# A change to a kernel

A Trainium2 kernel in raw Bass. Each change is traced through the code before it is run; then its result is given, and at the end why.

## The inputs

From the reference program:

~~~python
D_MODEL = 1024
BATCH = 1
SEQ = 512
DEPTH = 2
CHUNK = 64
MIX_WIDTH = D_MODEL
ATT_HEADS = 8
ATT_HEAD_DIM = 64
ATT_WIDTH = ATT_HEADS * ATT_HEAD_DIM
LEFT_CHUNKS = 8
BAND = (LEFT_CHUNKS + 1) * CHUNK
REL_CLIP = 256
RET_HEADS = 4
RET_HEAD_DIM = 128
RET_WIDTH = RET_HEADS * RET_HEAD_DIM
SPLIT_WIDTHS = (ATT_WIDTH, ATT_WIDTH, ATT_WIDTH, ATT_WIDTH,
                RET_WIDTH, RET_WIDTH, RET_WIDTH, RET_WIDTH)
IN_WIDTH = sum(SPLIT_WIDTHS)
EPS = 1e-6
ROPE_BASE = 10000.0
NEG_INF = -1e30
DEPTH_2 = 1
D_MIX = D_MODEL
N_MIXERS = 4
GROUP_W = D_MIX // N_MIXERS
HEAD_DIM = 64
N_HEADS_GROUP = GROUP_W // HEAD_DIM
QK_SCALE = HEAD_DIM ** -0.5
POOL_WINDOWS = (2, 4, 8, 16)
POOL_CH = GROUP_W // len(POOL_WINDOWS)
MAX_WINDOW = 16
RWKV_DECAY_LORA = 64
RWKV_A_LORA = 64
RWKV_GATE_LORA = 128
RWKV_COLS = 3 * GROUP_W + RWKV_DECAY_LORA + RWKV_A_LORA + RWKV_GATE_LORA
RWKV_GN_EPS = 64e-5
GLA_GATE_LORA = 16
GLA_GATE_TAU = 16.0
GLA_COLS = 4 * GROUP_W + GLA_GATE_LORA
def setup_inputs(seed=0):
    out = dict(first_inputs(seed))
    for name, value in second_inputs(seed + 1).items():
        if name != "x":
            out[name + "_2"] = value
    return out
def setup_inputs(seed=0):
    import zlib
    import numpy as np
    out = dict(_drawn_inputs(seed))
    spreads = {}
    factors = {'rel_bias': 6.771,
     'pool_b_2': 8.0,
     'rwkv_w2_2': 2.879,
     'rwkv_k_k_2': 15.825,
     'rwkv_ln_w_2': 2.683,
     'rwkv_ln_b_2': 29.314}
    for name, (base, spread) in spreads.items():
        noise = np.random.default_rng([zlib.crc32(name.encode()), seed]).standard_normal(out[name].shape)
        drawn = base * np.exp(spread * noise) if base else spread * noise
        out[name] = __import__('jax').numpy.asarray(drawn.astype(out[name].dtype))
    for name, factor in factors.items():
        out[name] = (out[name] * factor).astype(out[name].dtype)
    return out
~~~

## The kernel

This version passes the check below. Parts that the changes do not touch are left out, as marked.

~~~python
import itertools
import math
from contextlib import ExitStack
import concourse.bass as bass
import numpy as np
from concourse import mybir
F32 = mybir.dt.float32
F32R = mybir.dt.float32r
I32 = mybir.dt.int32
ALU = mybir.AluOpType
ACT = mybir.ActivationFunctionType
AX_X = mybir.AxisListType.X
P = 128
# ... lines 14 to 32 left out
ORDER = (32, 16, 8, 4, 2, 1, 64, 128, 256)
# ... lines 34 to 59 left out
MIXER = {"same_head": (0, 128), "before": (128, 64), "upto": (192, 64), "pairs": (256, 7 * 128),
# ... lines 61 to 72 left out
    SHARED_BY.update((_name, _sem) for _name in _names.split(","))
# ... lines 74 to 76 left out
        self.sems, self.count, self.at, self.bank = {}, {}, {}, {}
# ... lines 78 to 86 left out
    def of(self, name, *key):
        if self.known is None:
            return self.sem(name), 1
        name, value = self.known[(name, *key)]
        return self.sem(name), value
# ... lines 92 to 104 left out
    def wait_ge(self, sem, value):
        if value > self.seen.get(sem.name, 0):
            self.seen[sem.name] = value
            self.e.wait_ge(sem, value)
# ... lines 109 to 133 left out
        self.nc, self.names, self.at, self.end = nc, names, -(-at // 32) * 32, end
    def room(self, name, *shape, dt=F32):
        self.names[name] = self.names.get(name, 0) + 1
        size = -(-int(np.prod(shape)) * 4 // 32) * 32
# ... lines 138 to 142 left out
class Memory:
# ... lines 144 to 171 left out
        self.banks = [ctx.enter_context(nc.psum_tensor(f"bank{i}", [P, 512], F32)) for i in range(BANKS)]
# ... lines 173 to 175 left out
        for norm, at in ((FFN_NORM[0], self.gates_at), (FFN_NORM[1], self.scores_at)):
# ... lines 177 to 214 left out
    def mixers(self, region, rotary_at, xg_at, phase_at, end):
# ... lines 216 to 238 left out
        m.near = r.room("near", 4, TT * P)
# ... lines 240 to 278 left out
        at, n = COLS[name]
# ... lines 280 to 283 left out
        at = COLS[name][0] + i
        return self.cols[rows, at:at + 1]
    def table(self, name):
        at, n = MIXER[name]
        return self.mix.mixer[:, at:at + n]
    def pairs(self, m):
        n = LEVELS.index(m)
        return self.table("pairs")[:, n * P:(n + 1) * P]
    def chunk_pairs(self, m):
        n = LEVELS.index(m) - 1
        return self.table("chunk_pairs")[:, n * CHUNK:(n + 1) * CHUNK]
    def pair_mask(self, m, n_tiles):
        v = halves(self.pairs(m), m, True)
# ... lines 297 to 313 left out
def halves(ap, m, right, dims="p (n c) -> p n c"):
    v = ap.rearrange(dims, c=2 * m) if "t" not in dims else ap.rearrange(dims, t=TT, c=2 * m)
    at = slice(m, 2 * m) if right else slice(0, m)
    return v[:, :, at] if len(v.shape) == 3 else v[:, :, :, at]
# ... lines 318 to 338 left out
def tensor_engine(e, s, mem, units):
    p, of, bank = Engine(e, s), s.of, s.bank
    banks, x = mem.banks, mem.x
    emptied, held, turn, used = [None] * BANKS, set(), [0], [0]
    def take(key, freed_by):
        i = turn[0] % BANKS
        while i in held:
            turn[0] += 1
            i = turn[0] % BANKS
        turn[0] += 1
        if emptied[i]:
            p.wait_ge(*of(*emptied[i]))
        bank[key], emptied[i] = i, freed_by
        return i
    def again(old, key, freed_by):
        i = bank[old]
        p.wait_ge(*of(*emptied[i]))
        bank[key], emptied[i] = i, freed_by
        held.discard(i)
        return i
    def group(out, pairs, *signal):
        for n, (lhsT, rhs) in enumerate(pairs):
            made = e.matmul(out, lhsT, rhs, start=n == 0, stop=n == len(pairs) - 1)
# ... lines 362 to 377 left out
    def feature_major(key, freed_by, n_units, k_tiles, rhs, made):
        i, k = take(key, freed_by), 0
# ... lines 380 to 391 left out
    def feature_pair(outs, k_tiles, rhs, made):
        two = [(key, take(key, freed_by), next_unit()) for key, freed_by in outs]
        for k in range(k_tiles):
            p.wait_ge(*of(*made(k)))
            for key, i, (n, high, low) in two:
# ... lines 397 to 400 left out
    def feature_steps(key, freed_by, k_tiles, rhs, made):
        i = take(key, freed_by)
# ... lines 403 to 459 left out
        for k, (made, squares) in enumerate(sums):
# ... lines 461 to 491 left out
    def layer(n):
        m = mem.layers[n]
        p.mark("TensorE at", "layer", n)
        def projected(name, f, *freed_by):
            feature_major((name, n, f), freed_by, 1, KT, xg, xg_low(n))
# ... lines 497 to 538 left out
        def filler():
            for name, f in [("qk", f) for f in QK_ORDER[2:]] + [("ag", f) for f in range(4)]:
                freed_by = "qk landed" if name == "qk" else "ag scaled"
                yield from feature_steps((name, n, f), (freed_by, n, f), KT, xg, xg_low(n))
# ... lines 543 to 597 left out
        for _ in filling:
            pass
        out = {}
        for step, (g, half, pair) in enumerate(OUT_STEPS):
            two = (4 * g + 2 * pair, 4 * g + 2 * pair + 1)
            if step == 3:
                held.difference_update(last_banks)
            if half:
                out.update((f, take(("out", n, f), ("out added", n, f))) for f in two)
                held.update(out[f] for f in two)
            i_unit, high, low = next_unit()
            for f in two:
                for key in range(4):
                    c = blk((f % 2) * 4 + key)
                    p.wait_ge(*(of("ret low", n, TT - 1) if half else of("att low", n, key)))
                    last = three_passes(banks[out[f]][:, :], (high[:, c], low[:, c]), m.y(4 * half + key),
                                        half == 1 and key == 0, half == 0 and key == 3)
                if f % 2:
                    last.then_inc(*p.up("weights used", i_unit))
                    if not half:
                        p.mark("out", n, f)
                elif not half:
                    last.then_inc(*p.up("out", n, f))
            if not half:
                held.difference_update(out[f] for f in two)
    def feed_forward(w):
        m, n = mem.ffn[w], FFN_NORM[w]
        p.mark("TensorE at", "ffn", w)
        order = [(what, f) for f in range(FT) for what in ("gate", "up")]
        def project(what, f):
            feature_major((what, w, f), (what + " scaled", w, f), 1, KT, xg, xg_low(n))
        first = 0 if n == MID_NORM else 2
        if first:
            feature_pair([((what, w, f), (what + " scaled", w, f)) for what, f in order[:2]], KT, xg, xg_low(n))
        for what, f in order[first:AHEAD]:
            project(what, f)
        (mid_sums() if n == MID_NORM else rms_sums(n))
        project(*order[AHEAD])
        (mid_spread() if n == MID_NORM else rms_spread(n))
        for what, f in order[AHEAD + 1:]:
            project(what, f)
        p.mark("xg read", n)
        output_product(n, 3, FT, lambda k: (m.h_high[:, k, :], m.h_low[:, k, :]),
                       lambda k: ("h low", w, k))
    def keep_busy(n):
        i = take(("unread", turn[0]), None)
        for _ in range(n):
            e.matmul(banks[i][:, :], mem.ones, mem.inv_rms, start=True, stop=True)
    def warm():
        i = take(("unread", turn[0]), None)
        p.wait_ge(*of("unread ones"))
        for _ in range(6):
            e.matmul(banks[i][:, :], mem.ones, mem.cos, start=True, stop=True)
    def mixers():
        m, n = mem.mix, MIX_NORM
        p.mark("TensorE at", "mixers")
        def projected(name, f, *freed_by):
            feature_major((name, f), freed_by, 1, KT, xg, xg_low(n))
        projected("pool in", 0, "pool in landed", 0)
        projected("pool in", 1, "pool in landed", 1)
        rms_norm(n)
        def pool_outputs():
            for f in range(2):
                for r in (slice(0, 64), slice(64, 128)):
                    i = take(("pool out", f, r.start), ("y pool", f, r.start))
                    p.wait_ge(*of("pooled"))
                    group(banks[i][r, :], [(m.pool_w[r, f, :], m.window[r, f, :])], "pool out", f, r.start)
        def linear_attention(name, fill):
            q2, k2, c2, v2 = m.operands[name]
            fill(0)
            p.wait_ge(*of("decay summed", name, 1))
            for two in HEAD_PAIRS:
                out = [take(("near", name, h), ("near", name, h)) for h in two]
                for t in range(TT):
                    for h, i in zip(two, out):
                        r, g = head_tile(h)
                        made = e.matmul(banks[i][:, blk(t)], k2[r, g, blk(t)], q2[r, g, blk(t)], start=True, stop=True)
                        if t == TT - 1:
                            made.then_inc(*p.up("near product", name, h))
            def scores(n):
# ... lines 678 to 690 stand in the diff
                    for two in HEAD_PAIRS:
                        out = [take(("pairs", name, n, h), ("far", name, n, h)) for h in two]
                        for k in range(2):
                            for h, i in zip(two, out):
                                r, g = head_tile(h)
                                if size == 128:
                                    made = e.matmul(banks[i][:, blk(k)], x2[r, g, blk(2 * k)], x2[r, g, blk(2 * k + 1)],
                                                    start=True, stop=True)
                                else:
                                    made = e.matmul(banks[i][:, k * 256:(k + 1) * 256], x2[r, g, blk(k)],
                                                    x2[r, g, 256:512], start=True, stop=True)
                                if k:
                                    made.then_inc(*p.up("pairs", name, n, h))
                p.mark("factors read", name, n)
            for n in range(len(ORDER)):
                if n + 1 < len(ORDER):
                    fill(n + 1)
                if name == "gla" and n == len(ORDER) - 1:
                    fill(len(ORDER))
                    keep_busy(2)
                scores(n)
            if name == "hgrn":
                fill(len(ORDER))
            last = len(ORDER) - 1
# ... lines 715 to 720 stand in the diff
                    for h in HEADS:
                        v_cols = slice(h * 64, (h + 1) * 64)
                        products = [(m.near[:, near_slot(h), blk(t)], v2[:, t, v_cols])]
                        if t % 2:
                            products.append((m.far[:, h, blk(t // 2)], v2[:, t - 1, v_cols]))
                        if t >= 2:
                            for key in range(2):
                                at = 256 + key * 256 + (t - 2) * P
                                products.append((m.far[:, h, at:at + P], v2[:, key, v_cols]))
                        at = (t % 2) * G + h * 64
                        group(banks[i][:, at:at + 64], products, "mixed", name, half)
        for f in range(2):
            projected("hgrn q", f, "hgrn q landed", f)
            projected("hgrn k", f, "hgrn k landed", f)
        p.wait_ge(s.loads("mixer tables"), 16 * 6)
        def gla_steps():
            i = take(("gla a",), ("gla a landed",))
            p.wait_ge(*of("gla weights"))
            for k in range(KT):
                r = slice(k % 4 * 32, k % 4 * 32 + 32)
                made = e.matmul(banks[i][r, :], m.gla_w[:, k, :], x[:, k, :], start=k < 4, stop=k >= 4)
            made.then_inc(*p.up("gla a"))
            for f in range(2):
                projected("gla q", f, "gla q landed", f)
                yield
                if f == 0:
                    for part in range(2):
                        i = take(("gla gate", part), ("gla sized", part))
                        p.wait_ge(*of("gla a landed"))
                        group(banks[i][:, :], [(m.gla_w2[:, blk(part)], m.ga)], "gla gate", part)
                projected("gla k", f, "gla k landed", f)
                yield
        values_h, others, values_g = token_major("v", "hgrn", 1, n), gla_steps(), token_major("v", "gla", 1, n)
        def fill_hgrn(n):
            if n == 0:
                next(values_h)
                next(values_h)
                pool_outputs()
            else:
                next(values_h if n < 3 else others if n < 7 else values_g)
        linear_attention("hgrn", fill_hgrn)
        def rwkv_steps():
            for f in range(8):
                projected("rwkv", f, "rwkv landed", f)
                yield
        def operand_steps():
            for f in range(2):
                for what, r in (("sigma", slice(0, 64)), ("a gate", slice(64, 128))):
                    i = take((what, f), (what, f))
                    p.wait_ge(*of("rwkv tanh"))
                    group(banks[i][:, :], [(m.lora[r, 0, blk(f)], m.mixed[r, 6, :])], what + " in", f)
            i = take(("key norm",), ("key floored",))
            p.wait_ge(*of("key squares"))
            for t in range(TT):
                for f in range(2):
                    at = 4 * t + 2 * f
                    group(banks[i][:, at:at + 2], [(m.key_sq[:, f, blk(t)], mem.table("same_head")[:, 0:P:64])], "key norm")
            yield
            yield
            for f in range(2):
                i = take(("key turned", f), ("key scaled", f))
                p.wait_ge(*of("key spread"))
                transposes(i, [flat(m.key_sq)[:, blk(2 * t + f)] for t in range(TT)], "key turned", f)
            yield
            for half in range(2):
                i = take(("gate out", half), ("g tok", half))
                p.wait_ge(*of("rwkv sigmoid"))
                for j in range(2):
                    group(banks[i][:, j * G:(j + 1) * G], [(m.mixed[:, 7, blk(2 * half + j)], m.lora[:, 1, :])],
                          "gate out", half)
            yield
        projections, operand_prep = rwkv_steps(), operand_steps()
        def fill_gla(n):
            if n < 2:
                if n == 0:
                    next(values_g)
                next(projections)
            elif n < 6:
                next(projections)
                if n in (2, 4):
# ... lines 801 to 812 left out
    def inverse(m):
        operand_of = {"AT": "kkE", "X": "kkE", "A_ak": "kI", "M_rk": "rE", "M_rb": "rE"}
        def gram(what, two, left, right):
            out = [take((what, h), {"AT": ("XT made", 2, h), "X": ("X made", 2, h)}.get(what, (what, h))) for h in two]
            p.wait_ge(*of(operand_of[what]))
            for t in range(TT):
                for c in (0, 1):
                    for h, i in zip(two, out):
# ... lines 821 to 826 left out
        def per_chunk(key, freed_by, left, right, out):
            i = take(key, freed_by)
# ... lines 829 to 848 left out
        for two in HEAD_PAIRS:
            gram("AT", two, m.bI, m.kkE)
            if not two[0]:
                bonus_sums(0)
                bonus_sums(1)
            gram("X", two, m.kkE, m.bI)
            if not two[0]:
                bonus_sums(2)
                bonus_sums(3)
            for t in two:
                turn_operands(t)
        held.discard(bonus)
        def side_products():
            for two in HEAD_PAIRS:
                gram("A_ak", two, m.kI, m.kkE)
                yield
                for h in two:
# ... lines 866 to 871 left out
                gram("M_rk", two, m.kI, m.rE)
                yield
                gram("M_rb", two, m.bI, m.rE)
                yield
        side = side_products()
        for size in (2, 4, 8, 16, 32):
            half_of = lambda ap, right, size=size: lambda t, c: halves(ap[rows_of(c), in_chunk(t)], size, right)
# ... lines 879 to 904 left out
        for two in HEAD_PAIRS:
            for h in two:
# ... lines 907 to 909 left out
            f = two[0] // 2
            out = [take(("W2T product", f, c), ("W2T", 2 * f + c)) for c in (0, 1)]
            for t in range(TT):
                for h in two:
# ... lines 914 to 1017 left out
def vector_engine(e, s, mem, units):
    v, of, x = Engine(e, s), s.of, mem.x
    done, used = [0], [0]
    def bank(*key):
        return mem.banks[s.bank[key]]
# ... lines 1023 to 1289 left out
        use()
    def feed_forward(w):
        m, n = mem.ffn[w], FFN_NORM[w]
        fence("ffn", w)
        use()
        if n == MID_NORM:
            for f in range(1, KT):
                weigh_square(f)
                if f in (3, 5):
                    use()
            use()
            mid_norm()
        else:
            use(AHEAD - 1)
            rms_norm(n)
        use()
        for f in range(FT):
            b = f % 2
            use(units_at(f))
            if n == MID_NORM and 1 <= f <= KT:
                layers_normed(f - 1)
            v.wait_ge(*of("gate", w, f))
            v.wait_ge(*of("rms ready", n))
            tt(m.gate[:, b, :], bank("gate", w, f)[:, :], mem.inv_rms, ALU.mult, "gate scaled", w, f)
            v.wait_ge(*of("up", w, f))
            tt(m.up[:, b, :], bank("up", w, f)[:, :], mem.inv_rms, ALU.mult, "up scaled", w, f)
            if f == 0:
                use()
            v.wait_ge(*of("silu", w, f))
            tt(m.up[:, b, :], m.gate[:, b, :], m.up[:, b, :], ALU.mult, "gated", w, f)
            v.wait_ge(*of("h high", w, f))
            tt(m.h_low[:, f, :], m.up[:, b, :], m.h_high[:, f, :].bitcast(F32), ALU.subtract, "h low", w, f)
        output_product(n, 3, 0.5)
    def mixers():
        m, n, small = mem.mix, MIX_NORM, mem.small
        fence("mixers")
        use(2)
        rms_norm(n)
        memset(m.p_in[:, :, 0:m.pad], 0.0, *STEP)
        tt(small[:, 168:170], mem.columns("pool_b"), mem.columns("pool_scale"), ALU.mult, "pool shift")
        v.wait_ge(*of("rms ready", n))
        for f in range(2):
            v.wait_ge(*of("pool in", f))
            tt(m.p_in[:, f, m.pad:], bank("pool in", f)[:, :], mem.inv_rms, ALU.mult, "pool in landed", f)
        def linear_attention(name, fill, mix):
            q2, k2, c2, v2 = m.operands[name]
            y = m.y_tok[name]
            for f in range(2):
                scan(c2[:, f, :], c2[:, f, :], "decay summed", name, f)
            def sides(n):
                return [halves(flat(ap), ORDER[n], side) for ap in (c2, m.E2[n % 2]) for side in (False, True)]
            def logs(n):
                size = ORDER[n]
                cl, cr, el, er = sides(n)
                nb = SEQ // size
                if size > 64:
                    right = halves(flat(c2), size // 2, True)
                    last = halves(flat(c2), size // 2, False)[:, :, size // 2 - 1:size // 2]
                    v.wait_ge(*of("exp factor", name, n - 1))
                    tt(right, right, last.to_broadcast([P, 2 * nb, size // 2]), ALU.add, *STEP)
                border = cl[:, :, size - 1:size].to_broadcast([P, nb, size])
                if n >= 2:
                    v.wait_ge(*of("factors read", name, n - 2))
                elif name == "gla":
                    v.wait_ge(*of("factors read", "hgrn", len(ORDER) - 1 - n))
                if size < 64:
                    tt(el, border, cl, ALU.subtract, *STEP)
                    tt(er, cr, border, ALU.subtract, "log factor", name, n)
                else:
                    tt(el, border, cl, ALU.subtract, "log factor", name, n)
            def factors(n):
                exps, k_and_q = by_halves(flat(m.E2[n % 2]), flat(k2), flat(q2), ORDER[n])
                v.wait_ge(*of("exp factor", name, n))
                tt(exps, exps, k_and_q, ALU.mult, "factors", name, n)
            logs(0)
            fill(0)
            factors(0)
            for h in HEADS:
                v.wait_ge(*of("near product", name, h))
                tt(tiles(m.near[:, near_slot(h), :]), tiles(bank("near", name, h)[:, :]), over_tiles(mem.ident), ALU.mult,
# ... lines 1370 to 1376 stand in the diff
                    near = flat(m.near[:, 2 * k:2 * k + 2, :]).rearrange("p (t n c) -> p t n c", t=2 * TT, c=2 * size)
                    v.wait_ge(*of("pairs", name, n, k))
                    v.wait_ge(*v.before())
                    e.copy_predicated(near[:, :, :, size:], mem.pair_mask(size, 2 * TT).bitcast(I32),
                                      data).then_inc(*v.up("pairs taken", name, n, k))
            for n in range(len(ORDER)):
                mix(n)
                if n + 1 < len(ORDER):
# ... lines 1385 to 1391 stand in the diff
                    fill(n + 1)
            fill(len(ORDER))
            mix(len(ORDER))
            def finish():
                squares = groups_of(flat(k2 if name == "hgrn" else mem.square), G)
                v.wait_ge(*of("mixed landed", name, 1))
                tt(squares, y, y, ALU.mult, *STEP)
                width = G if name == "hgrn" else 64
                n_norms = TT * G // width
                ms = small[:, 128:128 + n_norms]
                split = lambda ap: ap.rearrange("p t (h d) -> p (t h) d", d=width)
                reduce(ms, split(squares), "mean square", name)
                yield
                v.wait_ge(*of("root", name))
                recip(ms, ms, *STEP)
                tt(split(y), split(y), ms.unsqueeze(2).to_broadcast([P, n_norms, width]), ALU.mult, *STEP)
                v.wait_ge(*of("gate bent", name))
                tt(y, y, v2[:, :, G:], ALU.mult, "y made", name)
                yield
            return finish
        def value_steps(name):
            for u in range(KT // 2):
                use()
                yield
        lb, e_lb, keep_lb = small[:, 160:162], small[:, 162:164], small[:, 164:166]
        logits = mem.cols[:, COLS["lb_logits"][0]:COLS["lb_logits"][0] + 2]
        tt(e_lb, logits, logits, ALU.subtract, "lb centred")
        v.wait_ge(*of("lb raised"))
        recip(lb, e_lb, *STEP)
        tt(e_lb, e_lb, lb, ALU.mult, *STEP)
        tt(lb, e_lb, e_lb, ALU.subtract, *STEP)
        ts(keep_lb, lb, -1.0, 1.0, ALU.mult, ALU.add, *STEP)
        q2, k2, c2, _ = m.operands["hgrn"]
        low = m.E2[0]
        for f in range(2):
            use()
            v.wait_ge(*of("hgrn q", f))
            tt(q2[:, f, :], bank("hgrn q", f)[:, :], mem.inv_rms, ALU.mult, "hgrn q landed", f)
            use()
            v.wait_ge(*of("hgrn k", f))
            tt(k2[:, f, :], bank("hgrn k", f)[:, :], mem.inv_rms, ALU.mult, "hgrn k landed", f)
            v.wait_ge(*of("hgrn silu", f))
            v.wait_ge(*of("hgrn sigmoid", f))
            ts(c2[:, f, :], c2[:, f, :], keep_lb[:, f:f + 1], lb[:, f:f + 1], ALU.mult, ALU.add, *STEP)
            ts(k2[:, f, :], c2[:, f, :], -1.0, 1.0, ALU.mult, ALU.add, *STEP)
            ts(low[:, f, :], c2[:, f, :], 2.0 ** -60, None, ALU.max, ALU.bypass, *STEP)
            ts(c2[:, f, :], c2[:, f, :], 1e-30, 2.0 ** -60, ALU.max, ALU.min, "forget", f)
        v.wait_ge(s.loads("mixer tables"), 16 * 6)
        v.wait_ge(*of("hgrn logs"))
        tt(c2, c2, low, ALU.add, *STEP)
        def gla_steps():
            q2, k2, c2, v2 = m.operands["gla"]
            v.wait_ge(*of("gla a"))
            tt(m.ga, bank("gla a")[:, :], mem.inv_rms, ALU.mult, "gla a landed")
            for f in range(2):
                use()
                v.wait_ge(*of("gla q", f))
                stt(q2[:, f, :], bank("gla q", f)[:, :], 0.125, mem.inv_rms, ALU.mult, ALU.mult, "gla q landed", f)
                yield
                if f == 0:
                    for part in range(2):
                        v.wait_ge(*of("gla gate", part))
                        ts(c2[:, part, :], bank("gla gate", part)[:, :], mem.col("gla_b", part), 0.0, ALU.add, ALU.min,
                           "gla low", part)
                use()
                v.wait_ge(*of("gla k", f))
                tt(k2[:, f, :], bank("gla k", f)[:, :], mem.inv_rms, ALU.mult, "gla k landed", f)
                if f:
                    v.wait_ge(*of("gla logs"))
                    tt(flat(c2), flat(c2), flat(v2[:, 0:2, :]), ALU.subtract, *STEP)
                yield
        values_h, others, values_g = value_steps("hgrn"), gla_steps(), value_steps("gla")
        def fill_hgrn(n):
            if n == 0:
                next(values_h)
                next(values_h)
            else:
                next(values_h if n < 3 else others if n < 7 else values_g)
        finish_hgrn = linear_attention("hgrn", fill_hgrn, lambda n: None)
        mu = mem.cols[:, COLS["rwkv_mu"][0]:COLS["rwkv_mu"][0] + 8]
# ... lines 1472 to 1536 left out
    def inverse(m, finish_gla):
# ... lines 1538 to 1555 left out
        def side_products():
            for two in HEAD_PAIRS:
                for h in two:
# ... lines 1559 to 1564 left out
                for h in two:
                    masked("M_rk", m.M_rk[:, h, :], h, mem.table("upto"))
                yield
                for h in two:
# ... lines 1569 to 1571 left out
        for size in (2, 4, 8, 16, 32):
            def update(what, ap, right, h):
                part = halves(ap, size, right)
# ... lines 1575 to 1689 left out
def scalar_engine(e, s, mem, units, t):
    a, of, x = Engine(e, s), s.of, mem.x
    done, used = [0], [0]
    def bank(*key):
        return mem.banks[s.bank[key]]
    def act(out, in_, *signal, func=ACT.Identity, scale=1.0, bias=0.0, accum=None):
        if a.last:
            a.wait_ge(*a.before())
        e.activation(out, in_, func, bias=bias, scale=scale, accum_out=accum).then_inc(*a.up(*signal))
# ... lines 1699 to 1730 left out
        before = TIME_BEFORE.get(norm)
# ... lines 1732 to 1862 left out
            if j:
                a.wait_ge(*of("att out", n, j - 1))
            act(heads(m.inverse), small[:, at:at + 8].unsqueeze(2).to_broadcast([P, 8, 64]), "inverses spread", n, j)
        def inverse_rows(j):
            a.wait_ge(*of("inverses", n, j))
            act(m.inverse, bank("inverses", n, j)[:, :], "inverse rows", n, j)
        negate_strips(0, 1, 2, 3)
        filling = filler()
        for step in range(len(ATT_STEPS) + 2):
            if step < len(ATT_STEPS):
                scores(*ATT_STEPS[step])
                for _ in range(FILL_STEPS[step]):
                    next(filling, None)
            if step == 6:
                negate_strips(4, 5)
            if step == 10:
                negate_strips(6, 7)
            if step >= TT and step % TT == 0:
                spread_inverses(step // TT - 1)
            if 1 <= step <= len(ATT_STEPS):
                turn_probs(*ATT_STEPS[step - 1])
            if step < TT:
                turn_output(step)
            if TT < step < len(ATT_STEPS) and step % TT == 1:
                inverse_rows(step // TT - 1)
        for _ in filling:
            pass
        use()
        for j in range(4):
            a.wait_ge(*of("ag scaled", n, j))
            act(m.feat["ag"][:, j, :], m.feat["ag"][:, j, :], "ag bent", n, j, func=ACT.Silu)
        inverse_rows(3)
        for j in range(4):
            a.wait_ge(*of("att gated", n, j))
            act(m.att_high[:, j, :], m.raw_y[:, j, :], "att high", n, j)
        last = len(OUT_STEPS) - 1
        for step, (g, half, pair) in enumerate(OUT_STEPS):
            if 0 < step < last:
                use()
            if not half:
                for f in (4 * g + 2 * pair, 4 * g + 2 * pair + 1):
                    xg_high(NEXT_NORM[n], f)
                    if f == KT - 1:
                        use()
                    square(NEXT_NORM[n], f)
    def feed_forward(w):
        m, n = mem.ffn[w], FFN_NORM[w]
        fence("ffn", w)
        use(AHEAD)
        (mid_root() if n == MID_NORM else rms_root(n))
        use()
        rms_ready(n)
        if n == MID_NORM:
            mid_ready()
        use()
        for f in range(FT):
            b = f % 2
            use(units_at(f))
            a.wait_ge(*of("gate scaled", w, f))
            act(m.gate[:, b, :], m.gate[:, b, :], "silu", w, f, func=ACT.Silu)
            a.wait_ge(*of("gated", w, f))
            act(m.h_high[:, f, :], m.up[:, b, :], "h high", w, f)
        output_product(n, 3)
    def mixers():
        m, n, small = mem.mix, MIX_NORM, mem.small
        fence("mixers")
        use(2)
        rms_norm(n)
        def linear_attention(name, fill):
            q2, k2, c2, v2 = m.operands[name]
            def factor(n):
                size, x2 = ORDER[n], m.E2[n % 2]
                cr = halves(flat(c2), size, True)
                el, er = (halves(flat(x2), size, side) for side in (False, True))
                scale = 1.0 if name == "hgrn" else 1.0 / 16
                a.wait_ge(*of("log factor", name, n))
                if size < 64:
                    act(flat(x2), flat(x2), "exp factor", name, n, func=ACT.Exp, scale=scale)
                else:
                    act(er, cr, *STEP, func=ACT.Exp, scale=scale)
# ... lines 1943 to 1948 stand in the diff
                for h in HEADS:
                    a.wait_ge(*of("pairs", name, n, h))
                    act(m.far[:, h, at], bank("pairs", name, n, h)[:, 0:at.stop - at.start], "far", name, n, h)
            if name == "hgrn":
                fill(0)
                factor(0)
            else:
                factor(0)
                fill(0)
            for n in range(len(ORDER)):
                if n + 1 < len(ORDER):
                    factor(n + 1)
                    fill(n + 1)
                elif name == "gla":
                    fill(n + 1)
                scores(n)
            if name == "hgrn":
                fill(len(ORDER))
            for half in range(2):
                a.wait_ge(*of("mixed", name, half))
                if name == "gla" and half:
                    preset("XT", m.XT)
                act(m.y_tok[name][:, 2 * half:2 * half + 2, :], groups_of(bank("mixed", name, half)[:, :], G),
                    "mixed landed", name, half, scale=0.125 if name == "hgrn" else 1.0)
                if name == "gla" and not half:
                    a.wait_ge(*of("factors read", "gla", len(ORDER) - 1))
                    preset("X", m.X)
            def finish():
                width = G if name == "hgrn" else 64
                ms = small[:, 128:128 + TT * G // width]
                a.wait_ge(*of("mean square", name))
                act(ms, ms, "root", name, func=ACT.Sqrt, scale=1.0 / width, bias=EPS)
            return finish
        def bend_gate(name):
            gate = m.operands[name][3][:, :, G:]
            a.wait_ge(*of(landed("v", TT - 1), name, TT - 1))
            act(gate, gate, "gate bent", name, func=ACT.Sigmoid if name == "hgrn" else ACT.Silu)
        def value_steps(name):
            for u in range(KT // 2):
                use()
                if u == KT // 2 - 1:
                    a.wait_ge(*of("v", name))
                    for i in range(TT):
                        act(m.operands[name][3][:, i, :], bank("v", name, i)[:, :], "v landed by S", name, i,
                            scale=mem.inv_rms_t[:, i:i + 1])
                yield
        e_lb = small[:, 162:164]
        a.wait_ge(*of("lb centred"))
        act(e_lb, e_lb, "lb raised", func=ACT.Exp)
        q2, k2, c2, _ = m.operands["hgrn"]
        low = m.E2[0]
        for f in range(2):
            use()
            a.wait_ge(*of("hgrn q landed", f))
            act(q2[:, f, :], q2[:, f, :], "hgrn silu", f, func=ACT.Silu)
            use()
            a.wait_ge(*of("hgrn k landed", f))
            act(c2[:, f, :], k2[:, f, :], "hgrn sigmoid", f, func=ACT.Sigmoid)
        a.wait_ge(s.loads("mixer tables"), 16 * 6)
        a.wait_ge(*of("forget", 1))
        act(flat(low), flat(low), *STEP, func=ACT.Ln)
        act(flat(c2), flat(c2), "hgrn logs", func=ACT.Ln, scale=2.0 ** 60)
        def gla_steps():
            v2 = m.operands["gla"][3]
            use()
            yield
            use()
            for f in range(2):
                a.wait_ge(*of("gla low", f))
                act(v2[:, f, :], bank("gla gate", f)[:, :], "gla sized", f, func=ACT.Abs, bias=mem.col("gla_b", f))
            sizes = flat(v2[:, 0:2, :])
            act(sizes, sizes, *STEP, func=ACT.Exp, scale=-1.0)
            yield
            use()
            act(sizes, sizes, "gla logs", func=ACT.Ln, bias=1.0)
            yield
            use()
            bend_gate("hgrn")
            yield
        values_h, others, values_g = value_steps("hgrn"), gla_steps(), value_steps("gla")
# ... lines 2029 to 2104 left out
    def inverse(m, finish_gla):
# ... lines 2106 to 2112 left out
        def side_products():
            for two in HEAD_PAIRS:
                yield
                for h in two:
# ... lines 2117 to 2123 left out
        for size in (2, 4, 8, 16, 32):
# ... lines 2125 to 2215 left out
    g, of = Engine(e, s), s.of
# ... lines 2217 to 2312 left out
        for size in (2, 4, 8, 16, 32):
# ... lines 2314 to 2332 left out
    q, of, x = Engine(e, s), s.of, mem.x
# ... lines 2334 to 2363 left out
def constants():
# ... lines 2365 to 2377 left out
        at, n = MIXER[name]
# ... lines 2379 to 2384 left out
    put("pairs", np.stack([pair(m, r, c) for m in LEVELS], 1).astype(f32))
# ... lines 2386 to 2457 left out
~~~

## The check

Each version is built for the chip and then run in the instruction-level simulator with its race detector on. The run must end, and the outputs must be finite and agree with the reference within bounds. A version can fail by a data race, a semaphore race, a deadlock, NaN or inf, wrong values, a read of memory that it has not written, or a refusal by the build. The simulator fills memory that was never written with NaN and refuses most reads of bytes that still belong to an earlier tile. The race detector takes semaphore waits and drains, with what follows from them, as order. Queue order serves between TensorE's matmuls and transposes, except in the row-tile case below; on another engine it does not order a compute instruction's write after an earlier compute instruction's read, whatever the distance. It also counts as data races, when nothing orders them, two engines on one PSUM bank and 32-partition quadrant, reads included; two matmuls from different row tiles of one tiling mode into one bank and quadrant; and two Pool instructions in which different Q7 cores both read or both write the same 16 partitions, the cores being counted from each operand's start partition. A wait on an engine's compute instruction covers its earlier compute instructions. Most reads of SBUF or PSUM bytes last written under another tensor's name are refused, padding included.

## Change 1, to the kernel above

~~~diff
--- before.py
+++ after.py
@@ -678,13 +678,18 @@
                 size, x2 = ORDER[n], m.E2[n % 2]
                 p.wait_ge(*of("factors", name, n))
                 if size <= 64:
-                    two = [take(("pairs", name, n, k), ("pairs taken", name, n, k)) for k in range(2)]
+                    freed_by = "pairs copied" if size == 64 else "pairs taken"
+                    two = [take(("pairs", name, n, k), (freed_by, name, n, k)) for k in range(2)]
                     for g in range(2):
                         for t in range(TT):
                             for k, i in enumerate(two):
                                 et, at = x2[64 * k:64 * k + 64, g, blk(t)], g * G + t * 64
-                                made = e.matmul(banks[i][:, at:at + 64].rearrange("p (n c) -> p n c", c=size), et,
-                                                halves(et, size, True), start=True, stop=True)
+                                if size == 64:
+                                    made = e.matmul(banks[i][0:64, at:at + 64], et[:, 0:64], et[:, 64:128],
+                                                    start=True, stop=True)
+                                else:
+                                    made = e.matmul(banks[i][:, at:at + 64].rearrange("p (n c) -> p n c", c=size), et,
+                                                    halves(et, size, True), start=True, stop=True)
                                 if g and t == TT - 1:
                                     made.then_inc(*p.up("pairs", name, n, k))
                 else:
@@ -715,6 +720,7 @@
             for half in range(2):
                 i = take(("mixed", name, half), ("mixed landed", name, half))
                 p.wait_ge(*of("near done", name))
+                p.wait_ge(*of("pairs copied", name, ORDER.index(64), 1))
                 p.wait_ge(*of("far", name, last - 1 + half, 3))
                 p.wait_ge(*of(landed("v", 3), name, 3))
                 for t in (2 * half, 2 * half + 1):
@@ -1370,7 +1376,7 @@
                    "near", name, h)
             def scores(n):
                 size = ORDER[n]
-                if size > 64:
+                if size >= 64:
                     return
                 for k in range(2):
                     data = bank("pairs", name, n, k)[:, :].rearrange("p (t n c) -> p t n c", t=2 * TT, c=size)
@@ -1385,7 +1391,7 @@
                     logs(n + 1)
                 if n:
                     scores(n - 1)
-                    if ORDER[n - 1] == 64:
+                    if ORDER[n] == 64:
                         v.mark("near done", name)
                 if n + 1 < len(ORDER):
                     factors(n + 1)
@@ -1943,6 +1949,13 @@
                     act(el, el, "exp factor", name, n, func=ACT.Exp, scale=scale)
             def scores(n):
                 size = ORDER[n]
+                if size == 64:
+                    a.wait_ge(*of("near", name, 3))
+                    for k in range(2):
+                        near = m.near[0:64, 2 * k:2 * k + 2, :].rearrange("p h (t c) -> p (h t) c", c=P)
+                        a.wait_ge(*of("pairs", name, n, k))
+                        act(near[:, :, 64:], bank("pairs", name, n, k)[0:64, :].rearrange("p (t c) -> p t c", c=64),
+                            "pairs copied", name, n, k)
                 if size <= 64:
                     return
                 at = slice(0, 256) if size == 128 else slice(256, 768)
~~~

### Trace

**Step 1. The hunks in order.**
- Hunk 1 (TensorE `scores`): for `size == 64` the two "pairs" banks are freed by "pairs copied", not "pairs taken". The matmul writes `banks[i][0:64, at:at + 64]` from `et[:, 0:64]` and `et[:, 64:128]`.
- Hunk 2 (TensorE, "mixed" products): an added wait on ("pairs copied", name, 6, 1).
- Hunk 3 (VectorE `scores`): returns for size 64, so ("pairs taken", name, 6, k) is no longer raised.
- Hunk 4 (VectorE loop): "near done" is marked on the trip with `ORDER[n] == 64`, one trip earlier.
- Hunk 5 (ScalarE `scores`): for size 64, a wait on ("near", name, 3), then two `act` copies from the pairs banks into `m.near[0:64, ...]`, raising "pairs copied".

**Step 2. Index and shapes.** `ORDER = (32, 16, 8, 4, 2, 1, 64, 128, 256)`, so size 64 is n = 6. SEQ 512 over P 128 gives TT = 4. `e_lb`, `groups_of(..., G)` and `at = (t % 2) * G + h * 64` with four heads give G = 256.
- `et` is [64 partitions, 128]. `et[:, 0:64]` is lhsT with K = 64, M = 64. `et[:, 64:128]` is rhs with N = 64. The output is [64, 64], matching `banks[i][0:64, at:at + 64]`.
- `at`: g=0,t=0 gives 0; g=0,t=3 gives 192; g=1,t=0 gives 256; g=1,t=3 gives 448, ending at 512. The bank is covered on partitions 0 to 63.
- Both operands start at partition 64k, and the output at partition 0. The Trainium skill, "TensorE: Matmul & The Clock Gate", states that the tile position follows these start partitions, at 0/32/64/96: row 0 or 64, column 0. Both are allowed.

**Step 3. Do two row tiles share a bank?** k = 0 reads rows 0 to 63 and writes `two[0]`; k = 1 reads rows 64 to 127 and writes `two[1]`. Consecutive `take` calls advance `turn`, so these are different banks. An earlier use of the bank from another row tile is ordered by `p.wait_ge(*of(*emptied[i]))`, since the freeing reader waited on that matmul. Each matmul has `start=True, stop=True` on its own columns; the bits cleared matter to no accumulation.

**Step 4. Does ScalarE read only written PSUM?** It reads `[0:64, :]`, all 512 columns, which step 2 shows written. The wait ("pairs", name, 6, k) is raised on the matmul with `g and t == TT - 1`, the last into bank k, and a wait covers earlier TensorE instructions. Partitions 64 to 127 are not read. VectorE no longer touches these two banks for n = 6, so only ScalarE follows TensorE there.

**Step 5. Destination layout.** `m.near` is [P, 4, 512]. `m.near[0:64, 2k:2k+2, :]` as "p (h t) c" with c = 128 is [64, 8, 128]; `[:, :, 64:]` is [64, 8, 64]. The source as "p (t c)" with c = 64 is [64, 8, 64], block g·4 + t. Block (h t) = h·4 + t lines up, the same order as VectorE's `t=2 * TT` view of `m.near[:, 2 * k:2 * k + 2, :]`. ScalarE may read PSUM and write SBUF, per the Trainium skill, "PSUM — Partial Sum Buffer". The dtype of `m.near` is the `room` default F32.

**Step 6. Are the values the same?** The old matmul made [128, 64]: all 128 keys of the tile against the right-half queries. `copy_predicated` with `pair_mask(64, ...)` kept the selected rows. For a block of 128, a pair at level 64 has its key in the left half (rows 0 to 63) and its query in the right half. Rows 64 to 127 of `et` hold query factors (`by_halves` puts k left, q right), so they cannot be kept. The new copy takes exactly rows 0 to 63, columns 64 to 127. The body of `pair` is left out, so the mask is not checked entry by entry. Rows 64 to 127 keep what "near" and the smaller levels wrote.

**Step 7. ScalarE write against VectorE's writes of `m.near`.** The "near" `tt` writes each whole slot. `a.wait_ge(*of("near", name, 3))` waits on the last head and covers heads 0 to 2.
VectorE's `copy_predicated` for sizes 32 down to 1 has output `near[:, :, :, size:]` on all 128 partitions. For size 32 this includes columns 96 to 127 on partitions 0 to 63, which overlap the new ScalarE write. Is that ordered? Chain for n = 6:
- VectorE trip 5: `logs(6)`, `scores(4)`, `factors(6)`. Trip 6: `logs(7)`, `scores(5)`, mark, `factors(7)`.
- TensorE `scores(6)` waits ("factors", name, 6), which covers VectorE's `scores(0)` to `scores(4)`. ScalarE's wait on ("pairs", name, 6, k) inherits that. Sizes 32, 16, 8, 4, 2 are ordered.
- `scores(5)`, size 1, is issued in trip 6, after `factors(6)`. Its output `near[:, :, :, 1:]` with c = 2 names every odd column on all partitions, including columns 65, 67, ... 127 on partitions 0 to 63 of slots 2k, 2k+1. These overlap ScalarE's write.

**Step 8. What does ScalarE know of `scores(5)` before its copy?** ScalarE trip 6: `factor(7)`, `fill(7)`, `scores(6)`.
- `factor(7)` waits ("log factor", name, 7), from `logs(7)`, which is issued before `scores(5)`. Not covering.
- `fill(7)` for hgrn is `next(values_g)`, one `use()`. VectorE's own `fill(7)` comes after `scores(5)` in trip 6. The bodies of `use` are left out. ScalarE's `value_steps` prints no wait on VectorE.
- Through TensorE: trip 6 is `fill(7)`, then `scores(6)`. `take` for n = 6 waits for the previous holder of each bank. The n = 5 banks were taken just before; rotation over the banks gives later ones, with `fill(7)` between, so the printed waits are on older signals, not ("pairs taken", name, 5, k), unless held banks shrink the rotation to wrap onto them. `token_major` is left out. For hgrn it holds four "v" banks at most at a time for each name; with hgrn's values finished at n = 2 and gla's four taken at `fill(7)`, the takes run: n = 5 two, `fill(7)` four, n = 6 two, eight distinct banks when none other is held. The four "v" takes and the two n = 6 takes then fall on the six banks other than n = 5's. No wait on "pairs taken" 5 arises.
- In the other direction, VectorE `scores(5)` waits only ("pairs", name, 5, k) and `v.before()`, never "pairs copied".

The two writes, on different engines, name the same bytes with no order either way. The mask would leave those bytes alone in value, but the output pattern covers them.

**Step 9. Remaining waits.** "near done" is marked after `scores(5)`, the last VectorE write of `m.near`; hunk 2 adds the wait on k = 1, covering k = 0. The read of `m.near` by "mixed" is ordered after both. For gla, the "near" rewrite follows "near product" on TensorE, after hgrn's "mixed". Deadlock? ScalarE `scores(6)` needs TensorE `scores(6)`, which needs `factors(6)`, issued in VectorE trip 5 after ("exp factor", 6) from ScalarE trip 5. Banks freed by "pairs copied" are retaken later. No cycle appears.

**Step 10. Weighing.** Shapes, banks, values and liveness hold. The fault found is the size-1 `copy_predicated` against the new ScalarE copy on `m.near[0:64]`, odd columns 65 to 127, first in hgrn at n = 6. The missing order does not depend on schedule. A hidden wait in `use` could supply it, but none is printed. The forecast is a data race.

Verdict before the run: it fails with a data race (chance of passing: 14 in 100).

### Result

The version failed with a data race.

~~~text
RaceCondition: Single-core race (core 0)
WRITE(sb_near_1_139) without proper synchronization with prior op WRITE(sb_near_1_139) which is DVE instruction #716, but this WRITE is only synchronized with DVE instructions through #715.
Prior Instruction I-11058 : DVE CopyPredicated wait:S[log_factor]>=8 out=[dt.float32@sb_near_1_139_set+1:[[2048, 128], [2, 512]]] in=[dt.int32@sb_mixer_1_120_set+1025:[[2176, 128], [0, 8], [2, 64]], dt.float32@bank3_set:[[512, 128], [1, 512]]]  update:S[pairs_taken]++1
Current Instruction I-14225 : ACT Activation wait:S[weights_high]>=165 out=[dt.float32@sb_near_1_139_set+64:[[2048, 64], [128, 8], [1, 64]]] in=[dt.float32@bank1_set:[[512, 64], [1, 512]], 0, 1, 0] func=ActivationFunctionType.Identity  update:S[pairs_copied]++1
~~~

## Why change 1 failed

Another version passed the same check. Against the failing version:

~~~diff
--- before.py
+++ after.py
@@ -1950,7 +1950,7 @@
             def scores(n):
                 size = ORDER[n]
                 if size == 64:
-                    a.wait_ge(*of("near", name, 3))
+                    a.wait_ge(*of("pairs taken", name, n - 1, 1))
                     for k in range(2):
                         near = m.near[0:64, 2 * k:2 * k + 2, :].rearrange("p h (t c) -> p (h t) c", c=P)
                         a.wait_ge(*of("pairs", name, n, k))
~~~

The two writes in the message both land in slots 0 and 1 of `m.near`. I-11058 is VectorE's size-1 `copy_predicated` (`scores(5)`, k = 0): offset 1, step 2, so every odd column on 128 partitions. I-14225 is the new ScalarE `act` into `near[:, :, 64:]` on partitions 0 to 63. They share the odd columns 65 to 127 of each 128-block.

In trip 6 VectorE issues `logs(7)` and then `scores(5)`. ScalarE's `factor(7)` waits on "log factor" 7, likely #715, since #716 waits `S[log_factor]>=8`, which also points to hgrn. The new waits are older: "near" 3, and "pairs" 6, which through TensorE reaches `factors(6)`. So #716 is not covered.

The rule comes from the check and the message: writes by two engines to the same bytes need a semaphore order. Before the change, the size-64 write was VectorE's own, behind `v.wait_ge(*v.before())`.

The repair waits on `("pairs taken", name, n - 1, 1)`, VectorE's last write of `m.near`. That wait covers k = 0 and the "near" writes. It is a real order, not a silencing.

The size-1 mask likely selects none of the shared elements. Harm on a chip then depends on whether `copy_predicated` rewrites unselected elements (not run).

The trace in hindsight. Steps 7 and 8 decided it and named the pair in the message.

Step 6 is false in "Rows 64 to 127 of `et` hold query factors": `et` is [64, 128], so these are its columns 64 to 127, which became output rows. Its "all 128 keys of the tile" is false too: only the left 64 columns of `et` hold key factors.

Step 8 rested on the left-out `use`, `token_major` and ScalarE's own `fill` for hgrn. The message settles all three: ScalarE is ordered only through #715. Bank3 for n = 5 and bank1 for n = 6 fit the guessed rotation 3, 4, then four takes, then 1, 2. Step 6 rested on the left-out `pair`; the passing version confirms the values in the simulator.

To carry over. When one write in a series to a shared buffer moves to another engine, find the last write left on the old engine whose output pattern overlaps it, masked elements of a predicated copy included. Check that the new engine waits on that instruction, not on an earlier one.
